# A change to a kernel

A Trainium2 kernel in raw Bass. Each change is traced through the code before it is run; then its result is given, and at the end why.

## The inputs

From the reference program:

~~~python
D_MODEL = 1024
BATCH = 1
SEQ = 256
DEPTH = 2
DEC_BATCH = 1
DEC_SEQ = 64
PAST_LEN = 256
CHUNK = 64
D_PLE = 256
N_ATT = (DEPTH + 1) // 2
N_REC = DEPTH // 2
HEAD_DIM = 64
FOX_HEADS = 8
Q_BLOCK = 128
SWA_HEADS = 8
SWA_KV_HEADS = 2
SWA_GROUP = SWA_HEADS // SWA_KV_HEADS
WINDOW = 128
WINDOW_CHUNKS = WINDOW // CHUNK
ML_HEADS = 4
ML_QK = 128
ML_V = 256
D_FF = 4096
CONV_W = 3
EPS = 1e-6
NEG = -1e30
ATT_SIZES = (FOX_HEADS * HEAD_DIM, FOX_HEADS * HEAD_DIM, FOX_HEADS * HEAD_DIM, FOX_HEADS, SWA_HEADS * HEAD_DIM, SWA_KV_HEADS * HEAD_DIM, SWA_KV_HEADS * HEAD_DIM)
REC_SIZES = (ML_HEADS * ML_QK, ML_HEADS * ML_QK, ML_HEADS * ML_V, ML_HEADS, ML_HEADS, ML_HEADS * ML_V)
ATT_IN = 3 * FOX_HEADS * HEAD_DIM + FOX_HEADS + SWA_HEADS * HEAD_DIM + 2 * SWA_KV_HEADS * HEAD_DIM
REC_IN = 2 * ML_HEADS * ML_QK + 2 * ML_HEADS * ML_V + 2 * ML_HEADS
ATT_OUT = (FOX_HEADS + SWA_HEADS) * HEAD_DIM
REC_OUT = ML_HEADS * ML_V
~~~

The reference program's inputs, by name, type and shape:

~~~text
x_prompt: float32 [1, 256, 1024]
x_sample: float32 [1, 64, 1024]
p_prompt: float32 [2, 1, 256, 256]
p_sample: float32 [2, 1, 64, 256]
cache_fox_k: float32 [1, 1, 256, 8, 64]
cache_fox_v: float32 [1, 1, 256, 8, 64]
cache_fox_logf: float32 [1, 1, 256, 8]
cache_swa_k: float32 [1, 1, 128, 2, 64]
cache_swa_v: float32 [1, 1, 128, 2, 64]
state_mlstm_c: float32 [1, 1, 4, 128, 256]
state_mlstm_n: float32 [1, 1, 4, 128]
state_mlstm_m: float32 [1, 1, 4]
state_ffn_conv: float32 [2, 1, 2, 4096]
ln_mix_pre: float32 [2, 1024]
ln_mix_post: float32 [2, 1024]
ln_ffn_pre: float32 [2, 1024]
ln_ffn_post: float32 [2, 1024]
w_att_in: float32 [1, 1024, 2312]
fox_fb: float32 [1, 8]
swa_sink: float32 [1, 8]
w_att_out: float32 [1, 1024, 1024]
w_rec_in: float32 [1, 1024, 3080]
rec_ig_b: float32 [1, 4]
rec_fg_b: float32 [1, 4]
rec_norm: float32 [1, 1024]
w_rec_out: float32 [1, 1024, 1024]
w_ffn_up: float32 [2, 1024, 8192]
ffn_conv_w: float32 [2, 3, 4096]
ffn_conv_b: float32 [2, 4096]
w_ffn_down: float32 [2, 4096, 1024]
w_ple: float32 [2, 256, 1024]
w_ple_gate: float32 [2, 1024, 1024]
~~~

## The kernel

This version passes the check below. Parts that the changes do not touch are left out, as marked.

~~~python
from contextlib import ExitStack
import concourse.bass as bass
from concourse import mybir
ACT = mybir.ActivationFunctionType
ALU = mybir.AluOpType
F32 = mybir.dt.float32
F32R = mybir.dt.float32r
X = mybir.AxisListType.X
P = 128
D = 1024
KT = D // P
TP, TS = 256, 64
T = TP + TS
# ... lines 14 to 25 left out
             + [("og", 2), ("og", 3), ("v", 6), ("v", 7)] + [("og", j) for j in range(4, 8)])
REC_COLS = [{"q": 0, "k": 512, "v": 1024, "og": 2056}[kind] + P * j for kind, j in REC_UNITS]
REC_AT = {unit: i for i, unit in enumerate(REC_UNITS)}
UNITS, at = {}, 0
for l, n_in in ((0, len(ATT_COLS)), (1, len(REC_COLS))):
    for name, n in ((f"in{l}", n_in), (f"out{l}", 8), (f"up{l}", 2 * FT), (f"down{l}", FT), (f"ple{l}", 2), (f"gate{l}", 8)):
        UNITS[name] = at
        at += n
# ... lines 34 to 40 stand in the diff
         ("S", 0), ("pe", 2), ("pe", 3), ("vt", 0), ("norm", 0), ("u", 6), ("narrow", 0), ("cache", 0), ("cache", 1),
         ("PT", 0), ("S", 1), ("par", 2), ("par", 3), ("u", 7), ("norm", 1), ("PV", 0), ("cache", 2), ("cache", 3), ("o", 0), ("u", 8),
         ("PT", 1), ("S", 2), ("lf", 0), ("u", 9), ("norm", 2), ("PV", 1), ("vt", 1), ("o", 1), ("u", 10)]
    for s in range(2, 6):
        e += [("PT", s), ("S", s + 1)]
        e += [("u", 2 * s + 7), ("norm", s + 1)] if s < 5 else [("norm", s + 1), ("u", 2 * s + 7)]
        e += [("PV", s)] + ([("vt", s - 1)] if s > 2 else [])
        e += [("o", s)] + ([("u", 2 * s + 8)] if s < 5 else [])
# ... lines 49 to 61 left out
def group_order():
    o = [("x", 0), ("x", 1), ("par", 1)] + [("x", j) for j in range(2, KT)] + [("in0", i) for i in range(4)]
# ... lines 64 to 91 left out
        o += [(f"out{l}", i) for i in range(2, 8)]
        o += [("Cp", h) for h in range(MH)] if l else [("kt", i) for i in range(5)]
        o += [(f"up{l}", i) for i in range(2 * FT)]
        o += [(f"down{l}", 0), (f"cs{l}", 0)] + [(f"down{l}", i) for i in range(1, 8)] + [(f"ple{l}", i) for i in range(8)]
        o += [(f"gate{l}", i) for i in range(8 if l == 0 else 7)]
    return o + [("y", 0), ("y", 1), ("y", 2), ("gate1", 7), ("y", 3), ("y", 4), ("y", 5), ("y_end", 0)]
GROUPS = {key: n for n, key in enumerate(group_order())}
assert len(GROUPS) == len(group_order())
# ... lines 100 to 105 stand in the diff
        b = fixed.get(key)
        if b is None:
            k = int(key[0] in upper)
            b = 4 * k + turn[k] % 4
            turn[k] += 1
        banks.append(b)
        previous.append(last.get(b))
# ... lines 113 to 117 left out
VECTOR_TILES = [j for j in range(KT) if j not in POOL_TILES]
def eights(stage, j):
    return 8 * (NORMS[stage] // 2) + j + 1
def encoder_step(nc, I, O):
    ctx = ExitStack()
    with ctx:
        def sb(name, shape, dt=F32):
            return ctx.enter_context(nc.sbuf_tensor(name, shape, dt))
        made = {}
        def sem(name):
            if name not in made:
                made[name] = ctx.enter_context(nc.semaphore(name))
            return made[name]
# ... lines 131 to 148 left out
        xtok = scratch("xtok", [P, 3, D])
# ... lines 150 to 153 left out
        wnr = scratch("wnr", [P, 2, KT, 8])
# ... lines 155 to 190 left out
        FrowR = scratch("FrowR", [104, TP + PAST + TS], F32R)
# ... lines 192 to 202 left out
        wide = scratch("wide", [P, KT, 100], F32R)
# ... lines 204 to 207 left out
        sdec = scratch("sdec", [P, MH, TS])
# ... lines 209 to 211 left out
        xT = sb("xT", [P, KT, T])
        hH = sb("hH", [P, KT, T], F32R)
        hL = sb("hL", [P, KT, T], F32R)
        mix = sb("mix", [P, KT, T])
        sqb = sb("sqb", [P, KT, T])
# ... lines 217 to 227 left out
        Frow = cv[:].rearrange("p s t -> p (s t)")[0:8, 0:TP + PAST + TS]
# ... lines 229 to 237 left out
        wnH = sb("wnH", [P, 2, KT, 8], F32R)
        wnL = sb("wnL", [P, 2, KT, 8], F32R)
        ident = sb("ident", [P, P])
        ones = sb("ones", [P, P])
# ... lines 242 to 250 left out
        bank = [ctx.enter_context(nc.psum_tensor(f"bank{i}", [P, 512], F32)) for i in range(8)]
# ... lines 252 to 254 left out
        def gid(name, i=0):
            return GROUPS[name, i]
        def gbank(g):
            return bank[BANKS[g]]
        def done(g):
            return bank_done[BANKS[g]]
        READ = {}
        def read_by(name, signal, n, earlier=0):
            for i in range(n):
                READ[gid(name, i)] = (signal, earlier + i + 1)
        for n, i in enumerate((1, 0, 2, 3)):
# ... lines 266 to 272 stand in the diff
                                ("vtok", "vtok_read", 8), ("Y", "Yn", 12), ("Cs", "C_new", MH), ("Cp", "Cp", MH), ("heads", "mo_f", 8)):
            read_by(name, signal, n)
        for i in range(6):
            READ[gid("y", i)] = ("ytok", i + 1)
        for l in range(2):
            for name, signal, n in (("cs", "csT", 1), ("ple", "ple_sb", 8), ("gate", "sigm", 8), ("out", "mixed", 8), ("down", "ffn_mixed", 8)):
                read_by(f"{name}{l}", signal, n, l * n)
            for i in range(2 * FT):
                READ[gid(f"up{l}", i)] = (("us" if i % 2 else "gp") + str(l), i // 2 + 1)
# ... lines 282 to 293 left out
        for gi in range(len(GROUPS)):
# ... lines 295 to 297 left out
        def bank_free(eng, g):
            if PREVIOUS[g] is not None:
                name, value = READ[PREVIOUS[g]]
                eng.wait_ge(sem(name), value)
        def bank_full(eng, g, it=0):
            signal, value = FULL[g]
            eng.wait_ge(signal, value + it)
        def y_columns(half):
            return slice(0, 512) if half == 0 else slice(512, 896)
# ... lines 307 to 309 left out
        def add_squares(eng, ops, stage):
            for j in range(1, KT - 1):
                k = (KT - 2) * NORMS[stage] + j
                eng.wait_ge(sem("sq"), 8 * NORMS[stage] + j + 1)
                if j > 1:
                    eng.wait_ge(sem("sq_added"), k - 1)
                ops.tensor_tensor(sqb[:, 0, :], sqb[:, 0, :], sqb[:, j, :], ALU.add).then_inc(sem("sq_added"), 1)
        def pieces(s):
            n = T if s > 3 else P + TS
            return [(4, 0, 0, P), (4, P, P, TP), (5, 0, 384, P), (5, P, 384 + P, TP), (6, 0, 768, n)]
# ... lines 320 to 328 stand in the diff
                if u >= R:
                    sp.wait_ge(lo_ready, u - R + 1)
                dst = raw[:, u % R, :].rearrange("p (k c) -> p k c", k=src.shape[1])
# ... lines 332 to 339 stand in the diff
                with sp.Fori(0, FT // 2) as it:
                    for s in range(4):
                        u = u0 + s
                        sp.wait_ge(lo_ready, it * 4 + (u - R + 1))
                        c = it * (2 * P) + (s // 2) * P + (s % 2) * FF
                        src = I["w_ffn_up"][l][:, bass.ds(c, P)].rearrange("(k p) c -> p k c", p=P)
                        dst = raw[:, u % R, :].rearrange("p (k c) -> p k c", k=KT)
                        sp.dma_start(dst, src).then_inc(raw_landed[u % R], 16)
                u0 = UNITS[f"down{l}"]
                with sp.Fori(0, KT) as it:
                    for s in range(4):
                        u = u0 + s
                        sp.wait_ge(lo_ready, it * 4 + (u - R + 1))
                        src = I["w_ffn_down"][l][s * D:(s + 1) * D, bass.ds(it * P, P)].rearrange("(k p) c -> p k c", p=P)
                        dst = raw[:, u % R, :].rearrange("p (k c) -> p k c", k=KT)
                        sp.dma_start(dst, src).then_inc(raw_landed[u % R], 16)
                for i in range(2):
                    load(UNITS[f"ple{l}"] + i, I["w_ple"][l][:, i * 512:(i + 1) * 512].rearrange("(k p) c -> p k c", p=P))
                for i in range(8):
                    load(UNITS[f"gate{l}"] + i, col_unit(I["w_ple_gate"][l], i * P))
            for half in range(2):
                c = y_columns(half)
                for t in range(3):
                    sp.wait_ge(sem("ytok"), 3 * half + t + 1)
                    dst = O["y_prompt"][0, t * P:t * P + P] if t < 2 else O["y_sample"][0]
                    sp.dma_start(dst[:, c], xtok[0:TOK[t][1], t, c]).then_inc(sem("y_stored"), 16)
            sp.wait_ge(sem("y_end"), 1)
            sp.dma_start(O["y_prompt"][0, :, 896:D].rearrange("(t p) c -> p t c", p=P), xtok[:, 0:2, 896:D]).then_inc(sem("y_stored"), 16)
            sp.wait_ge(sem("y_end"), 2)
            sp.dma_start(O["y_sample"][0, :, 896:D], xtok[0:TS, 2, 896:D]).then_inc(sem("y_stored"), 16)
            sp.wait_ge(sem("y_stored"), 16 * 8)
        @block.gpsimd
        def _(pool):
# ... lines 373 to 379 left out
            link(g.memset(ident[:], 0.0))
            link(g.affine_select(out=ident[:], in_=ident[:], compare_op=ALU.not_equal, fill=1.0, base=0,
# ... lines 382 to 385 left out
            g.memset(ones[:], 1.0).then_inc(sem("const"), 1)
# ... lines 387 to 399 left out
            link(g.tensor_copy(MS[0:64, TP:T], MFox[0:64, 256:320]))
            link(g.tensor_copy(MS[64:128, TP:T], MFox[64:128, 320:384]))
# ... lines 402 to 410 left out
            pool.dma_start(kcs[:], I["cache_swa_k"][0, 0].rearrange("p h d -> p (h d)")).then_inc(ld_band, 16)
            pool.dma_start(vcs[:], I["cache_swa_v"][0, 0].rearrange("p h d -> p (h d)")).then_inc(ld_band, 16)
            pool.dma_start(sinkb[:], I["swa_sink"][0:1, :].to_broadcast([P, NH])).then_inc(ld_band, 16)
            for l in range(2):
                pool.dma_start(petok[:, l, 0:2, :], I["p_prompt"][l, 0].rearrange("(t p) d -> p t d", p=P)).then_inc(ld_pe, 16)
                pool.dma_start(petok[0:TS, l, 2, :], I["p_sample"][l, 0]).then_inc(ld_pe, 16)
            for i, nm in enumerate(("w_att_in", "w_rec_in")):
                c = (1536, 2048)[i]
                pool.dma_start(wnr[:, i], I[nm][0][:, c:c + 8].rearrange("(k p) c -> p k c", p=P)).then_inc(sem("ld_narrow"), 16)
            pool.dma_start(prow[0:96, 0, :], I["ffn_conv_w"][0].rearrange("t (j c) -> (t j) c", c=P)).then_inc(par0, 16)
            pool.dma_start(prow[96:128, 0, :], I["ffn_conv_b"][0].rearrange("(j c) -> j c", c=P)).then_inc(par0, 16)
            inverse_rms("mixpre0")
            pool.dma_start(kcache[:], I["cache_fox_k"][0, 0].rearrange("(t p) h d -> p t (h d)", p=P)).then_inc(ld_cache, 16)
            pool.dma_start(bcol[:, 0:1], I["fox_fb"].rearrange("a h -> h a"), allow_slow_non_contiguous=True).then_inc(sem("ld_bias"), 16)
            pool.dma_start(bcol[0:4, 1:2], I["rec_ig_b"].rearrange("a h -> h a"), allow_slow_non_contiguous=True).then_inc(sem("ld_bias"), 16)
            pool.dma_start(bcol[0:4, 2:3], I["rec_fg_b"].rearrange("a h -> h a"), allow_slow_non_contiguous=True).then_inc(sem("ld_bias"), 16)
            pool.dma_start(bcol[0:4, 3:4], I["state_mlstm_m"][0].rearrange("a h -> h a"), allow_slow_non_contiguous=True).then_inc(sem("ld_bias"), 16)
            pool.dma_start(prow[0:96, 1, :], I["ffn_conv_w"][1].rearrange("t (j c) -> (t j) c", c=P)).then_inc(par, 16)
            pool.dma_start(prow[96:128, 1, :], I["ffn_conv_b"][1].rearrange("(j c) -> j c", c=P)).then_inc(par, 16)
            pool.dma_start(nrow[0:64, 1, :], I["state_ffn_conv"][1, 0].rearrange("r (j c) -> (r j) c", c=P)).then_inc(par, 16)
            for i, nm in enumerate(("ln_mix_pre", "ln_mix_post", "ln_ffn_pre", "ln_ffn_post")):
                pool.dma_start(nrow[64 + 8 * i:72 + 8 * i, 1, :], I[nm][1].rearrange("(j c) -> j c", c=P)).then_inc(par, 16)
            pool.dma_start(nrow[96:104, 1, :], I["rec_norm"][0].rearrange("(j c) -> j c", c=P)).then_inc(par, 16)
            pool.dma_start(vcache[:], I["cache_fox_v"][0, 0].rearrange("(t p) h d -> p t (h d)", p=P)).then_inc(ld_cache, 16)
            pool.dma_start(clf[:], I["cache_fox_logf"][0, 0].rearrange("(t p) h -> p t h", p=P)).then_inc(ld_cache, 16)
# ... lines 436 to 440 left out
            def post_pool(stage):
                inverse_rms(stage)
                pool.wait_ge(sem("rms_copied"), NORMS[stage] // 2 + 1)
                for i, j in enumerate(POOL_TILES):
# ... lines 445 to 447 left out
                    g.tensor_tensor(xT[:, j, :], xT[:, j, :], mix[:, j, :], ALU.add).then_inc(sem("x_pool"), 1)
            for l in range(2):
                if l == 0:
                    def spread_queries(s):
                        pool.wait_ge(sem("in_read0"), 3 + s if s < 4 else 7 + 3 * (s - 4))
                        tile = 4 + s if s < 4 else s - 4
                        g.tensor_copy(QB[0:64, s, 0:64], mix[0:64, tile, TP:T]).then_inc(sem("queries"), 1)
                        g.tensor_copy(QB[64:128, s, 64:128], mix[64:128, tile, TP:T]).then_inc(sem("queries"), 1)
                    pool.wait_ge(sem("in_read0"), 1)
                    for group in range(2):
                        for half in range(2):
                            g.tensor_copy(kdup[64 * half:64 * half + 64, group, :], kplain[64 * group:64 * group + 64, :]).then_inc(sem("keys_doubled"), 1)
# ... lines 460 to 466 left out
                    store(O["s_fox_logf"][0, 0], lftok[0:TS, 2, :])
# ... lines 468 to 471 left out
                    store(O["s_fox_v"][0, 0].rearrange("p h d -> p (h d)"), Vtok[0:TS, 2, :])
                    store(O["p_swa_v"][0, 0].rearrange("p h d -> p (h d)"), Stok[:, 1, P:2 * P])
                    store(O["s_swa_v"][0, 0, 64:128].rearrange("p h d -> p (h d)"), Stok[0:TS, 2, P:2 * P])
                else:
                    signal, value = FULL[gid("down0", 7)]
                    pool.wait_ge(signal, value)
                    g.memset(wide[:].bitcast(F32), 0.0)
                    g.memset(selM[:].bitcast(F32), 0.0).then_inc(sem("M_zero"), 1)
                    pool.dma_start(C[:, :, 0:DV], I["state_mlstm_c"][0, 0].rearrange("h k v -> k h v")).then_inc(sem("ld_state"), 16)
                    pool.dma_start(C[:, :, DV:DV + 1], I["state_mlstm_n"][0, 0].rearrange("h (k a) -> k h a", a=1),
                                   allow_slow_non_contiguous=True).then_inc(sem("ld_state"), 16)
                    pool.dma_start(m0[:], I["state_mlstm_m"][0].to_broadcast([P, MH])).then_inc(sem("ld_state"), 16)
# ... lines 484 to 495 left out
                    for e in recurrent_events():
                        if e[0] == "W":
                            h = e[1]
                            pool.wait_ge(sem("sdec"), h + 1)
                            bank_full(pool, gid("W", h))
                            g.tensor_tensor(mix[:, h, TP:T], mix[:, h, TP:T], sdec[:, h, :], ALU.mult).then_inc(sem("q_scaled"), 1)
# ... lines 502 to 508 left out
                    store(O["p_ml_m"][0].rearrange("a h -> h a"), G[32:36, TP - 1:TP], True)
# ... lines 510 to 516 left out
                if l == 0:
                    pool.wait_ge(sem("kt_read"), 5)
                    store(O["p_fox_k"][0, 0].rearrange("(t p) h d -> p t (h d)", p=P), Ktok[:, 0:2, :])
                    store(O["s_fox_k"][0, 0].rearrange("p h d -> p (h d)"), Ktok[0:TS, 2, :])
                    store(O["p_swa_k"][0, 0].rearrange("p h d -> p (h d)"), Stok[:, 1, 0:P])
                    store(O["s_swa_k"][0, 0, 64:128].rearrange("p h d -> p (h d)"), Stok[0:TS, 2, 0:P])
# ... lines 523 to 526 left out
                def ffn_round(it):
                    for s in range(2):
                        pool.wait_ge(sem(f"gelu{l}"), it * 2 + (s + 1))
                        pool.wait_ge(sem(f"us{l}"), it * 2 + (s + 1))
                        g.tensor_tensor(fb[:, s, 0:TP], cv[:, s, 0:TP], us[:, s, 0:TP], ALU.mult)
                        g.tensor_tensor(fb[:, s, TP:T], cv[:, s, TP + 2:T + 2], us[:, s, TP:T], ALU.mult)
# ... lines 533 to 547 left out
        def _(pe):
            mmul = nc.tensor.matmul
            trans = nc.tensor.transpose
            def block3(u, k, out, rh, rl, first, last, end):
                a, b = wh[:, u % R, k * P:(k + 1) * P], wl[:, u % R, k * P:(k + 1) * P]
                mmul(out, a, rh[:, k, :], start=first, stop=False)
                mmul(out, a, rl[:, k, :], start=False, stop=False)
                m = mmul(out, b, rh[:, k, :], start=False, stop=last)
# ... lines 556 to 564 left out
            def ahead(us, gs, rh, rl, hi_wait, lo_wait):
                for k in range(8):
                    hi_wait(k)
                    for u, gi in zip(us, gs):
# ... lines 569 to 571 left out
                        for w in (wh, wl):
                            mmul(gbank(gi)[:, 0:T], w[:, u % R, k * P:(k + 1) * P], rh[:, k, :], start=w is wh and k == 0, stop=False)
                    lo_wait(k)
                    for u, gi in zip(us, gs):
                        m = mmul(gbank(gi)[:, 0:T], wh[:, u % R, k * P:(k + 1) * P], rl[:, k, :], start=False, stop=k == 7)
# ... lines 577 to 580 left out
            def stats(stage):
                for j in (0, KT - 1):
                    if j:
                        pe.wait_ge(sem("sq"), 8 * NORMS[stage] + KT)
                    else:
                        pe.wait_ge(sem("sq_added"), (KT - 2) * (NORMS[stage] + 1))
                    for t, c in enumerate((0, P, T - P)):
                        m = mmul(bank[4][:, t:t + 1], sqb[:, j, c:c + P], ones[:, 0:1], start=j == 0 and t == 0, stop=j > 0,
                                 skip_group_check=True)
                m.then_inc(sem("sq_sum"), 1)
            def spread_rms(stage, b=5, signal="rms_rows"):
                for t, (t0, n) in enumerate(TOK):
                    pe.wait_ge(sem("diag"), 3 * NORMS[stage] + t + 1)
                    m = mmul(bank[b][:, t0:t0 + n], ones[:], diag[:, t, P - n:P], start=True, stop=True)
                m.then_inc(sem(signal), 1)
# ... lines 596 to 600 left out
            def turn_rows(gi, n_rows, src, col):
                for t, (t0, n) in enumerate(TOK):
                    m = trans(gbank(gi)[:, t0:t0 + n], src(t, n)[:, col * P:(col + 1) * P], ident[0:n, 0:n])
                m.then_inc(done(gi), 1)
            pe.wait_ge(sem("const"), 1)
            pe.wait_ge(sem("const_step"), 3)
            def parameters(i):
                l, rows = i // 2, (prow, nrow)[i % 2]
                n = (P, 96 + 8 * l)[i % 2]
# ... lines 610 to 628 stand in the diff
                pe.wait_ge(sem("narrow_split"), 1)
                out = gbank(gi)[0:8, 0:T]
                for k in range(KT):
                    mmul(out, wnH[:, l, k, :], hH[:, k, :], start=k == 0, stop=False)
                    mmul(out, wnH[:, l, k, :], hL[:, k, :], start=False, stop=False)
                    m = mmul(out, wnL[:, l, k, :], hH[:, k, :], start=False, stop=k == KT - 1)
                m.then_inc(done(gi), 1)
# ... lines 636 to 650 left out
            def input_attention():
                ahead([UNITS["in0"] + i for i in range(FIRST)], [gid("in0", i) for i in range(FIRST)], hH, hL,
                      *prenorm_waits("mixpre0"))
                in_unit(0, 2, lambda k: stats("mixpre0") if k == 5 else None)
                in_unit(0, 3, rms_at("mixpre0", 6))
# ... lines 656 to 690 left out
            def turn_cache(j):
# ... lines 692 to 697 left out
                for t in range(2 if j < 4 else 1):
                    m = trans(gbank(gi)[:, t * P:(t + 1) * P], kcache[:, t, j * P:(j + 1) * P] if j < 4 else kcs[:], ident[:])
                m.then_inc(done(gi), 1)
            def turn_forget():
# ... lines 702 to 704 left out
                for t, (t0, n) in enumerate(TOK):
                    trans(gbank(gi)[0:n, t * 8:t * 8 + 8], lfz[0][:, t0:t0 + n], ident[0:8, 0:8])
                for t in range(2):
                    m = trans(gbank(gi)[0:8, 64 + t * P:64 + (t + 1) * P], clf[:, t, :], ident[:])
                m.then_inc(done(gi), 1)
            def turn_tok(name, i):
# ... lines 711 to 713 left out
                pe.wait_ge(sem("in_read0"), (2 if i == 0 else 9 + 3 * (i - 1)) if name == "vt" else (1 if i == 0 else 8 + 3 * (i - 1)))
                for t, (t0, n) in enumerate(TOK):
                    m = trans(gbank(gi)[0:n, t * P:(t + 1) * P], src[:, t0:t0 + n], ident[:])
                m.then_inc(done(gi), 1)
            def scores(s):
# ... lines 719 to 721 left out
                if fox:
                    pe.wait_ge(sem("in_read0"), 8 + 3 * p)
# ... lines 724 to 727 left out
                else:
                    pe.wait_ge(sem("in_read0"), 3 + p)
# ... lines 730 to 736 left out
                if fox:
                    for t in range(2):
                        for half in range(2):
                            hf, h = 64 * half, 2 * p + half
                            mmul(bank[4 + half][:, t * P:t * P + (t + 1) * P], selR[hf:hf + 40, h:h + 1].to_broadcast([40, P]),
                                 FrowR[hf:hf + 40, 0:(t + 1) * P], start=t == 0, stop=False, skip_group_check=True)
                    mmul(bank[6][:, 0:T], selS[:, 2 * p:2 * p + 2, :].rearrange("p a b -> p (a b)"), FrowR[0:40, TP:TP + T],
                         start=True, stop=False, skip_group_check=True)
                for t in range(2):
                    for half in range(2):
                        hf = 64 * half
                        m = mmul(bank[4 + half][:, t * P:t * P + (t + 1) * P], q[hf:hf + 64, t * P:(t + 1) * P], k[hf:hf + 64, 0:(t + 1) * P],
# ... lines 749 to 752 left out
                mmul(bank[6][:, 0:w], QB[:, s, :], kc, start=not fox, stop=True, skip_group_check=True)
                mmul(bank[6][:, w:w + TS], QB[:, s, :], k[:, TP:T], start=False, stop=True, skip_group_check=True).then_inc(sem("s_done"), 1)
            def turn_weights(s):
                b = s % 2
                for half in range(2):
                    gi = gid(("pt_e", "pt_o")[half], s)
                    bank_free(pe, gi)
                    pe.wait_ge(sem("p_ready"), 5 * s + 2 * half + 2)
                    for i, c in enumerate((0, P, 2 * P)):
                        m = trans(gbank(gi)[:, i * P:(i + 1) * P], S_sb[:, b, 384 * half + c:384 * half + c + P], ident[:])
# ... lines 763 to 769 left out
                trans(gbank(gi)[0:64, n * P:(n + 1) * P], S_sb[:, b, 768 + n * P:768 + n * P + 64], ident[:]).then_inc(done(gi), 1)
# ... lines 771 to 813 left out
            def input_recurrent():
                for e in recurrent_events():
# ... lines 816 to 834 left out
                    elif name == "spread":
# ... lines 836 to 840 left out
                        mmul(gbank(gi)[:, 0:T], selM[:, h:h + 1].to_broadcast([36, P]), NM[:], start=True, stop=True).then_inc(done(gi), 1)
                    elif name == "W":
# ... lines 843 to 849 left out
                        mmul(b[0:TS, 384:448], k[:, TP:T], q[:, TP:T], start=True, stop=True).then_inc(done(gi), 1)
# ... lines 851 to 874 left out
                        pe.wait_ge(sem("P"), h + 1)
# ... lines 876 to 887 left out
                    elif name == "Cs":
# ... lines 889 to 892 left out
                        mmul(gbank(gi)[:, 0:DV + 1], Kg[0:TS, h, 2, :], Vaug[0:TS, h, 2, :], start=True, stop=True).then_inc(done(gi), 1)
# ... lines 894 to 900 left out
            for l in range(2):
# ... lines 902 to 940 left out
                for i in range(8):
# ... lines 942 to 946 left out
                    if i == 0:
                        gi = gid(f"cs{l}", 0)
                        bank_free(pe, gi)
                        trans(gbank(gi)[:, 0:P], cs[:].rearrange("p a j -> p (a j)"), ident[:]).then_inc(done(gi), 1)
                stats(f"ffnpost{l}")
                for i in range(8):
# ... lines 953 to 959 left out
                    for k in range(2):
                        c = k * 512 + (i % 4) * P
                        a, b = wh[:, u % R, c:c + P], wl[:, u % R, c:c + P]
                        mmul(out, a, peH[:, 2 * l + k, :], start=k == 0, stop=False)
                        mmul(out, a, peL[:, 2 * l + k, :], start=False, stop=False)
                        m = mmul(out, b, peH[:, 2 * l + k, :], start=False, stop=k == 1)
# ... lines 966 to 969 left out
                def turn_y(half):
                    tiles = range(4 * half, 4 + 3 * half)
                    for t, (t0, n) in enumerate(TOK):
                        gi = gid("y", 3 * half + t)
                        bank_free(pe, gi)
                        pe.wait_ge(sem("x_out1"), tiles[-1] + 1)
                        for i, j in enumerate(tiles):
                            m = trans(gbank(gi)[0:n, i * P:(i + 1) * P], xT[:, j, t0:t0 + n], ident[:])
                        m.then_inc(done(gi), 1)
                def turn_last_tile():
# ... lines 980 to 982 left out
                    for t, (t0, n) in enumerate(TOK):
                        m = trans(gbank(gi)[0:n, t * P:(t + 1) * P], xT[:, 7, t0:t0 + n], ident[:])
# ... lines 985 to 995 left out
        def _(act):
            A = nc.scalar.activation
            for i, nm in enumerate(("ln_mix_pre", "ln_mix_post", "ln_ffn_pre", "ln_ffn_post")):
                act.dma_start(nrow[64 + 8 * i:72 + 8 * i, 0, :], I[nm][0].rearrange("(j c) -> j c", c=P)).then_inc(sem("ld_norms0"), 16)
            act.dma_start(nrow[0:64, 0, :], I["state_ffn_conv"][0, 0].rearrange("r (j c) -> (r j) c", c=P)).then_inc(sem("ld_norms0"), 16)
            def hi(u, it=None):
                if it is None:
                    if u >= N_UNITS:
                        return
                    act.wait_ge(raw_landed[u % R], 16 * (u // R + 1))
                    if u >= R:
                        act.wait_ge(unit_used, u - R + 1)
                else:
                    act.wait_ge(raw_landed[u % R], it * 16 + 16 * (u // R + 1))
                    act.wait_ge(unit_used, it * 4 + (u - R + 1))
                A(wh[:, u % R, :], raw[:, u % R, :], ACT.Copy).then_inc(hi_ready, 1)
            def prenorm(l, j, col, between=None):
                A(hH[:, j, :], xT[:, j, :], ACT.Copy, scale=NC[:, l, col + j:col + j + 1]).then_inc(sem("h_hi"), 1)
                if between:
                    between()
                A(sqb[:, j, :], xT[:, j, :], ACT.Square).then_inc(sem("sq"), 1)
            def rms_for_pool(stage):
                act.wait_ge(sem("rms_again"), NORMS[stage] // 2 + 1)
                A(rstd2[:], bank[7][:, 0:T], ACT.Copy).then_inc(sem("rms_copied"), 1)
            def tok_copy(name, i):
                gi = gid(name, i)
                b = gbank(gi)
                bank_full(act, gi)
                dst, c = (Stok, P if name == "vt" else 0) if i == 0 else ((Vtok if name == "vt" else Ktok), (i - 1) * P)
                t = 1 if (name, i) == ("kt", 0) else 0
                A(dst[:, t:2, c:c + P], b[:, t * P:TP].rearrange("p (t c) -> p t c", c=P), ACT.Copy)
                A(dst[0:TS, 2, c:c + P], b[0:TS, TP:TP + P], ACT.Copy).then_inc(sem(f"{name}_read"), 1)
# ... lines 1028 to 1036 left out
            def pt_copy(s):
                gi = gid("pt_e", s)
                bank_full(act, gi)
                if s:
                    act.wait_ge(done(gid("o", s - 1)), s)
                A(PTe[:], gbank(gi)[:, 0:384], ACT.Copy).then_inc(sem("pt_e"), 1)
                gi = gid("pt_s", s)
                bank_full(act, gi)
                n = 2 if s > 3 else 1
                A(PTs[:, 0:n * P], gbank(gi)[:, 0:n * P], ACT.Copy)
                A(PTs[0:64, n * P:(n + 1) * P], gbank(gi)[0:64, n * P:(n + 1) * P], ACT.Copy).then_inc(sem("pt_s"), 1)
            def o_hi(s):
                gi = gid("o", s)
# ... lines 1050 to 1062 stand in the diff
                    if j == 3:
                        hi(3)
                act.wait_ge(sem("ld_narrow"), 32)
                A(wnH[:].rearrange("p a b c -> p (a b c)"), wnr[:].rearrange("p a b c -> p (a b c)"), ACT.Copy).then_inc(sem("narrow_hi"), 1)
                act.wait_ge(sem("const2"), 1)
                for r0 in range(0, P, 32):
                    ins = A(selR[r0:r0 + 8, :], ident[0:8, 0:8], ACT.Copy)
                ins.then_inc(sem("sel"), 1)
                act.wait_ge(sem("sel"), 1)
                A(selS[:], selR[0:40, :].bitcast(F32).unsqueeze(2).to_broadcast([40, NH, 64]), ACT.Copy).then_inc(sem("sel"), 1)
                for i in range(4):
                    hi(i + R)
                for name, i in attention_events():
                    if name == "u":
                        hi(i + R)
                    elif name == "S":
                        weights(i)
                        if i == 0:
                            act.wait_ge(sem("pe_f"), 4)
                            A(peH[:].rearrange("p a t -> p (a t)"), pef[:].rearrange("p a t -> p (a t)"), ACT.Copy).then_inc(sem("pe_hi"), 1)
                    elif name == "PT":
# ... lines 1084 to 1089 left out
                        elif i == 2:
                            act.wait_ge(sem("Frow"), 1)
                            A(FrowR[0:8, :], Frow, ACT.Copy)
                            A(FrowR[64:72, :], Frow, ACT.Copy).then_inc(sem("Frow_hi"), 1)
# ... lines 1094 to 1097 left out
            def input_recurrent():
                u0 = UNITS["in1"]
                act.wait_ge(sem("M_zero"), 1)
                for i, (part, c) in enumerate(((wnH, 0), (wnH, 4), (wnL, 0), (wnL, 4))):
                    ins = A(wide[:, :, 32 * i:32 * i + 4], part[:, 1, :, c:c + 4].bitcast(F32), ACT.Copy)
                ins.then_inc(sem("wide"), 1)
                A(selM[0:4, :], ident[0:4, 0:4], ACT.Copy)
                A(selM[32:36, :], ident[0:4, 0:4], ACT.Copy).then_inc(sem("sel_M"), 1)
                for e in recurrent_events():
                    name, a = e[0], e[1:]
                    if name == "unit":
                        i = a[0]
                        hi(u0 + i + R)
# ... lines 1111 to 1115 left out
                        elif i == 4:
                            act.wait_ge(sem("mu_ready"), 1)
                            A(NM[0:4, :], mu, ACT.Copy, scale=-1.0).then_inc(sem("mu_hi"), 1)
# ... lines 1119 to 1122 left out
                    elif name == "rows":
                        act.wait_ge(sem("rows_read"), 1)
                        A(tokG[:, 0:2, 32:36], tokG[:, 0:2, 32:36], ACT.Exp, scale=-1.0)
                        A(tokG[0:TS, 2, 32:36], tokG[0:TS, 2, 32:36], ACT.Exp, scale=-1.0).then_inc(sem("m_scales"), 1)
                    elif name == "narrow":
                        gi = gid("narrow1", 0)
                        bank_full(act, gi)
                        for part, dst in ((32, zf), (96, zl), (64, zi)):
                            ins = A(dst, gbank(gi)[part:part + 4, 0:T], ACT.Copy)
                        ins.then_inc(sem("z_parts"), 1)
                    elif name == "spread":
# ... lines 1134 to 1138 left out
                        A(sdec[:, h, :], gbank(gi)[:, TP:T], ACT.Exp, bias=m0[:, h:h + 1]).then_inc(sem("sdec"), 1)
                        for t, (c, w) in enumerate(((0, TP), (TP, P), (384, TS))):
# ... lines 1141 to 1143 left out
                    elif name == "ktok":
                        h = a[0]
                        gi = gid("ktok", h)
                        bank_full(act, gi)
                        act.wait_ge(sem("D"), h + 1)
                        for t, last in enumerate((TP - 1, 383, 447)):
                            n = TOK[t][1]
                            ins = A(Kg[0:n, h, t, :], gbank(gi)[0:n, t * P:(t + 1) * P], ACT.Copy, scale=Dm[0:n, h, last:last + 1])
                        ins.then_inc(sem("Kg"), 1)
                    elif name == "vtok":
                        h = a[0]
                        gi = gid("vtok", 2 * h)
                        bank_full(act, gi)
                        A(Vaug[:, h, 0:2, 0:DV], gbank(gi)[:, :].rearrange("p (t c) -> p t c", t=2), ACT.Copy).then_inc(sem("vtok_read"), 1)
                        gi = gid("vtok", 2 * h + 1)
                        bank_full(act, gi)
                        A(Vaug[0:TS, h, 2, 0:DV], gbank(gi)[0:TS, 0:DV], ACT.Copy).then_inc(sem("vtok_read"), 1)
                    elif name == "Y":
                        h = a[0]
                        if h >= 2:
                            bank_full(act, gid("heads", 2 * (h - 2) + 1))
                        for t in range(3):
                            n = TOK[t][1]
                            gi = gid("Y", 3 * h + t)
                            bank_full(act, gi)
                            A(Y[0:n, h % 2, t, :], gbank(gi)[0:n, 0:DV], ACT.Square, accum_out=yf["ss"][0:n, h % 2, t:t + 1]).then_inc(sem("Yss"), 1)
                    elif name == "heads":
                        for v in range(2):
                            j = 2 * a[0] + v
                            act.wait_ge(sem("mo_f"), j + 1)
                            A(OH[:, j, :], obuf[:, v, :], ACT.Copy).then_inc(sem("o_hi1"), 1)
            hi(0)
            for l in range(2):
# ... lines 1177 to 1180 left out
                for i in range(8):
                    gi = gid(f"out{l}", i)
                    bank_full(act, gi)
                    A(sqb[:, i, :], gbank(gi)[:, 0:T], ACT.Square).then_inc(sem("sq"), 1)
                    A(mix[:, i, :], gbank(gi)[:, 0:T], ACT.Copy, scale=NC[:, l, 72 + i:73 + i]).then_inc(sem("mixed"), 1)
                    hi(UNITS[f"out{l}"] + i + R)
                def prompt_state(h):
                    gi = gid("Cp", h)
                    bank_full(act, gi)
                    A(Cp[:, h, :], gbank(gi)[:, 0:DV + 1], ACT.Copy).then_inc(sem("Cp"), 1)
# ... lines 1191 to 1195 left out
                for j in range(KT):
# ... lines 1197 to 1204 left out
                def ffn_round(it, first=False):
# ... lines 1206 to 1209 left out
                    for s in range(2):
# ... lines 1211 to 1221 left out
                        A(FH[:, bass.ds(j, 1), :].rearrange("p a t -> p (a t)"), fb[:, s, :], ACT.Copy).then_inc(sem(f"f_hi{l}"), 1)
# ... lines 1223 to 1226 left out
                for i in range(8):
                    for q in range(4):
                        if q == 3:
# ... lines 1230 to 1232 left out
                            A(mix[:, i, :], gbank(gi)[:, 0:T], ACT.Copy, scale=NC[:, l, 88 + i:89 + i]).then_inc(sem("ffn_mixed"), 1)
                        hi(u0 + 4 * i + q + R)
                def ple_copy(i):
                    gi = gid(f"ple{l}", i)
                    bank_full(act, gi)
                    A(sqb[:, i, :], gbank(gi)[:, 0:T], ACT.Copy).then_inc(sem("ple_sb"), 1)
                def x_hi(i):
                    x_added(act, f"ffnpost{l}", i)
                    A(OH[:, i, :], xT[:, i, :], ACT.Copy).then_inc(sem("xs_hi"), 1)
# ... lines 1242 to 1255 left out
                for i in range(8):
# ... lines 1257 to 1261 left out
                    hi(UNITS[f"gate{l}"] + i + R)
# ... lines 1263 to 1265 left out
                    if l == 1 and i >= 6:
                        c = y_columns(i - 6)
                        for t, (_, n) in enumerate(TOK):
                            gi = gid("y", 3 * (i - 6) + t)
                            bank_full(act, gi)
                            A(xtok[0:n, t, c], gbank(gi)[0:n, 0:c.stop - c.start], ACT.Copy).then_inc(sem("ytok"), 1)
# ... lines 1272 to 1275 left out
        def _(dve):
# ... lines 1277 to 1285 left out
            def prenorm_lo(stage, l, j, col):
                dve.wait_ge(sem("h_hi"), eights(stage, j))
                V.scalar_tensor_tensor(out=hL[:, j, :], in0=xT[:, j, :], scalar=NC[:, l, col + j:col + j + 1],
                                       in1=hH[:, j, :].bitcast(F32), op0=ALU.mult, op1=ALU.subtract).then_inc(sem("h_lo"), 1)
            def mean_square(stage):
                dve.wait_ge(sem("sq_sum"), NORMS[stage] + 1)
                V.tensor_scalar(ms[:], bank[4][:, 0:3], 1.0 / D, EPS, ALU.mult, ALU.add).then_inc(sem("ms"), 1)
            def rms_diagonal(stage):
                dve.wait_ge(sem("rcol"), NORMS[stage] + 1)
                for t in range(3):
                    V.tensor_scalar(diag[:, t, :], ident[:], rcol[:, t:t + 1], None, ALU.mult).then_inc(sem("diag"), 1)
            def rms_rows(stage):
                dve.wait_ge(sem("rms_rows"), NORMS[stage] + 1)
                V.tensor_copy(rstd[:], bank[5][:, 0:T]).then_inc(sem("rstd"), 1)
                dve.wait_ge(sem("rstd"), NORMS[stage] // 2 + 1)
            def postnorm(stage, low, between):
# ... lines 1302 to 1307 left out
                for i, j in enumerate(VECTOR_TILES):
                    V.tensor_tensor(mix[:, j, :], mix[:, j, :], bank[5][:, 0:T], ALU.mult).then_inc(sem("post_vector"), 1)
                    dve.wait_ge(sem("post_vector"), k0 + i + 1)
                    V.tensor_tensor(xT[:, j, :], xT[:, j, :], mix[:, j, :], ALU.add).then_inc(sem("x_vector"), 1)
# ... lines 1312 to 1317 left out
            def scaled(l, i, dst, rows=slice(0, P), factor=None, src_rows=None, last=True, name=None):
# ... lines 1319 to 1327 left out
            def narrow(l, z):
                bank_full(dve, gid(f"narrow{l}", 0))
                s = sem(f"narrow_step{l}")
                scaled(l, 0, z[0], rows=slice(0, 8), last=False, name=f"narrow{l}").then_inc(s, 1)
# ... lines 1332 to 1340 left out
            def in0_read(i):
                bank_full(dve, gid("in0", i))
# ... lines 1343 to 1353 left out
            def scores_moved(s):
                fox, b = s > 3, s % 2
                if s >= 2:
                    bank_full(dve, gid("pt_s", s - 2))
# ... lines 1358 to 1360 left out
                masks = [MFox[:, 2 * P:], MFox[:, P:]] * 2 + [MS[:]] if fox else [MSwa[:, P:], MSwa[:]] * 2 + [MFox[:, 0:P + TS]]
                for i, (bk, c0, c, w) in enumerate(pieces(s)):
                    if i % 2 == 0:
                        dve.wait_ge(sem("s_done"), 3 * s + i // 2 + 1)
                    V.tensor_tensor_reduce(out=S_sb[:, b, c:c + w], in0=bank[bk][:, c0:c0 + w], in1=masks[i], scale=-1.0,
# ... lines 1366 to 1381 left out
            def pt_copy(s):
                gi = gid("pt_o", s)
                bank_full(dve, gi)
                if s:
                    dve.wait_ge(done(gid("o", s - 1)), s)
                V.tensor_copy(PTo[:], gbank(gi)[:, 0:384]).then_inc(sem("pt_o"), 1)
            def o_lo(s):
                dve.wait_ge(sem("o_hi0"), s + 1)
                j = K_ORDER[s]
                V.tensor_tensor(OL[:, j, :], gbank(gid("o", s))[:, 0:T], OH[:, j, :].bitcast(F32), ALU.subtract).then_inc(sem("o_lo0"), 1)
            def input_attention():
                def par_in(i):
# ... lines 1394 to 1416 stand in the diff
                add_squares(dve, V, "mixpre0")
                dve.wait_ge(sem("narrow_hi"), 1)
                V.tensor_tensor(wnL[:].rearrange("p a b c -> p (a b c)"), wnr[:].rearrange("p a b c -> p (a b c)"),
                                wnH[:].rearrange("p a b c -> p (a b c)").bitcast(F32), ALU.subtract).then_inc(sem("narrow_split"), 1)
                mean_square("mixpre0")
                lo(4)
                rms_diagonal("mixpre0")
                lo(5)
                rms_rows("mixpre0")
# ... lines 1426 to 1431 left out
                for name, i in attention_events():
# ... lines 1433 to 1435 left out
                    elif name == "par":
                        par_in(i)
                    elif name == "pe":
                        gi = gid("pe", i)
                        bank_full(dve, gi)
                        V.tensor_copy(pef[:, i, :], gbank(gi)[:, 0:T]).then_inc(sem("pe_f"), 1)
# ... lines 1442 to 1467 left out
            def cache_in(j):
                gi = gid("cache", j)
                bank_full(dve, gi)
# ... lines 1471 to 1473 left out
                for half in range(2):
                    for grp in range(2):
                        ins = V.tensor_copy(kcdup[64 * half:64 * half + 64, grp, :], gbank(gi)[64 * grp:64 * grp + 64, 0:P])
                ins.then_inc(sem("cache_read"), 1)
                for half in range(2):
                    src = sinkb[:].rearrange("p (a b) -> p a b", b=2)[:, :, half:half + 1]
                    rows = slice(64 * half, 64 * half + 64)
                    V.tensor_copy(sink5[:, :, 2 * half:2 * half + 1], src)
                    V.tensor_copy(sink5[:, :, 2 * half + 1:2 * half + 2], src)
# ... lines 1483 to 1486 left out
            def sum_forget():
                gi = gid("lf")
                bank_full(dve, gi)
# ... lines 1490 to 1496 left out
                total(0, TP, lfz[0][:, 0:TP], 0.0)
                total(TP, PAST, b[0:8, 64:64 + PAST], 0.0).then_inc(sem("lf_read"), 1)
                dve.wait_ge(sem("lf_read"), 1)
                total(TP + PAST, TS, lfz[0][:, TP:T], Frow[:, TP + PAST - 1:TP + PAST]).then_inc(sem("Frow"), 1)
            def gate_rows():
                s, gi = sem("narrow_step1"), gid("narrow1", 0)
                ps = gbank(gi)[0:4, 0:T]
                bank_full(dve, gi)
# ... lines 1505 to 1515 left out
            def running_rows():
# ... lines 1517 to 1522 left out
                for c, n in ((0, TP), (TP, TS)):
# ... lines 1524 to 1529 left out
                for c, n, first in ((0, TP, 0.0), (TP, TS, bcol[0:4, 3:4])):
# ... lines 1531 to 1535 left out
            def input_recurrent():
# ... lines 1537 to 1543 left out
                def in1_read(i):
                    bank_full(dve, gid("in1", i))
# ... lines 1546 to 1576 left out
                for e in recurrent_events():
# ... lines 1578 to 1600 left out
                    elif name == "rows":
# ... lines 1602 to 1605 left out
                        V.tensor_copy(tokG[0:TS, 2, :], src[0:TS, 2, :]).then_inc(sem("rows_read"), 1)
                    elif name == "spread":
# ... lines 1608 to 1611 left out
                        V.tensor_tensor(Dm[:, h, TP:448], gbank(gi)[:, P:T], MT[:, TP:448], ALU.add).then_inc(sem("D_raw"), 1)
                    elif name == "W":
# ... lines 1614 to 1620 left out
                        V.tensor_tensor(Pm[0:TS, h % 2, 384:448], gbank(gi)[0:TS, 384:448], Dm[0:TS, h, 384:448], ALU.mult).then_inc(sem("P"), 1)
# ... lines 1622 to 1644 left out
            for l in range(2):
# ... lines 1646 to 1660 left out
                def ffn_round(it, first=False):
                    for s in range(2):
# ... lines 1663 to 1668 left out
                        V.tensor_tensor(gp[:, s, 260:324], gbank(ga)[:, TP:T], rstd[:, TP:T], ALU.mult).then_inc(sem(f"gp{l}"), 1)
# ... lines 1670 to 1696 left out
                def x_lo(j):
                    dve.wait_ge(sem("xs_hi"), 8 * l + j + 1)
                    V.tensor_tensor(OL[:, j, :], xT[:, j, :], OH[:, j, :].bitcast(F32), ALU.subtract).then_inc(sem("xs_lo"), 1)
                u = UNITS[f"gate{l}"]
                postnorm(f"ffnpost{l}", x_lo, {0: u + 1, 2: u + 2, 4: u + 3})
                for i in range(8):
# ... lines 1703 to 1706 left out
                    V.tensor_tensor(xT[:, i, :], xT[:, i, :], sgb[:, i % 2, :], ALU.add).then_inc(sem(f"x_out{l}"), 1)
# ... lines 1708 to 1714 left out
            V.tensor_copy(xtok[:, 0:2, 896:D], gbank(gi)[:, 0:2 * P].rearrange("p (t c) -> p t c", t=2)).then_inc(sem("y_end"), 1)
            V.tensor_copy(xtok[0:TS, 2, 896:D], gbank(gi)[0:TS, 2 * P:3 * P]).then_inc(sem("y_end"), 1)
# ... lines 1717 to 1739 left out
~~~

## The check

Each version is built for the chip and then run in the instruction-level simulator with its race detector on. The run must end, and the outputs must be finite and agree with the reference within bounds. A version can fail by a data race, a semaphore race, a deadlock, NaN or inf, wrong values, a read of memory that it has not written, or a refusal by the build. The simulator fills memory that was never written with NaN and refuses most reads of bytes that still belong to an earlier tile.

## Change 1, to the kernel above

~~~diff
--- before.py
+++ after.py
@@ -34,7 +34,7 @@
 N_UNITS = at
 AHEAD = 3
 FIRST = 2
-WARM = 16
+WARM = 9
 K_ORDER = [4, 5, 6, 7, 0, 1, 2, 3]
 def attention_events():
     e = [("cache", 4), ("u", 4), ("pe", 0), ("pe", 1), ("par", 0), ("u", 5),
@@ -100,6 +100,7 @@
 def group_banks():
     fixed = {("pt_e", 7): 4, ("pt_o", 7): 5, ("pt_s", 7): 6}
     fixed.update({("o", s): 7 for s in range(8)})
+    fixed.update({("x", j): 4 + j % 4 for j in range(KT)})
     upper = ("rows", "spread", "W", "Y", "Cs")
     banks, turn, last, previous = [], [0, 0], {}, []
     for n, key in enumerate(group_order()):
@@ -266,7 +267,9 @@
             READ[gid("par", i)] = ("par_in", n + 1)
         for n, i in enumerate((4, 0, 1, 2, 3)):
             READ[gid("cache", i)] = ("cache_read", n + 1)
-        for name, signal, n in (("x", "x_in", 8), ("pe", "pe_f", 4), ("in0", "in_read0", 18),
+        for j in range(KT):
+            READ[gid("x", j)] = (("x_even", "x_odd")[j % 2], j // 2 + 1)
+        for name, signal, n in (("pe", "pe_f", 4), ("in0", "in_read0", 18),
                                 ("narrow0", "narrow_step0", 1), ("vt", "vt_read", 5), ("kt", "kt_read", 5), ("lf", "lf_read", 1),
                                 ("pt_e", "pt_e", 8), ("pt_o", "pt_o", 8), ("pt_s", "pt_s", 8), ("o", "o_lo0", 8), ("in1", "in_read1", 24),
                                 ("narrow1", "narrow_step1", 1), ("rows", "rows_read", 1), ("spread", "sdec", MH), ("W", "P", MH), ("ktok", "Kg", MH),
@@ -320,9 +323,11 @@
         block = ctx.enter_context(nc.Block())
         @block.sync
         def _(sp):
-            sp.dma_start(xtok[:, 0, :], I["x_prompt"][0, 0:P]).then_inc(sem("ld_x"), 16)
-            sp.dma_start(xtok[:, 1, :], I["x_prompt"][0, P:TP]).then_inc(sem("ld_x"), 16)
-            sp.dma_start(xtok[0:TS, 2, :], I["x_sample"][0]).then_inc(sem("ld_x"), 16)
+            def load_x(half):
+                landed = sem(f"ld_x{half}")
+                c = slice(half * 512, (half + 1) * 512)
+                sp.dma_start(xtok[:, 0:2, c], I["x_prompt"][0].rearrange("(t p) d -> p t d", p=P)[:, :, c]).then_inc(landed, 16)
+                sp.dma_start(xtok[0:TS, 2, c], I["x_sample"][0][:, c]).then_inc(landed, 16)
             def col_unit(w, c):
                 return w[:, c:c + P].rearrange("(k p) c -> p k c", p=P)
             def load(u, src):
@@ -332,8 +337,12 @@
                 sp.dma_start(dst, src).then_inc(raw_landed[u % R], 16)
             for l in range(2):
                 w_in, cols, w_out = (I["w_att_in"], ATT_COLS, I["w_att_out"]) if l == 0 else (I["w_rec_in"], REC_COLS, I["w_rec_out"])
+                if l == 0:
+                    load_x(0)
                 for i, c in enumerate(cols):
                     load(UNITS[f"in{l}"] + i, col_unit(w_in[0], c))
+                    if (l, i) == (0, 0):
+                        load_x(1)
                 for i in range(8):
                     load(UNITS[f"out{l}"] + i, col_unit(w_out[0], i * P))
                 u0 = UNITS[f"up{l}"]
@@ -610,19 +619,21 @@
                 gi = gid("par", i)
                 bank_free(pe, gi)
                 trans(gbank(gi)[:, 0:n], rows[0:n, l, :], ident[0:n, 0:n]).then_inc(done(gi), 1)
-            for i in range(WARM):
-                mmul(bank[7][:, 0:P], ones[:], ident[:], start=True, stop=True)
-            pe.wait_ge(sem("ld_x"), 48)
+            def throwaway(n):
+                for i in range(n):
+                    mmul(bank[3][:, 0:P], ones[:], ident[:], start=True, stop=True)
+            throwaway(WARM)
             for j in range(KT):
+                if j % 4 == 0:
+                    pe.wait_ge(sem(f"ld_x{j // 4}"), 32)
                 gi = gid("x", j)
                 bank_free(pe, gi)
                 turn_rows(gi, T, lambda t, n: xtok[0:n, t, :], j)
                 if j == 1:
                     pe.wait_ge(sem("ld_norms0"), 16 * 5)
                     parameters(1)
-                if j >= 3:
-                    for i in range(3):
-                        mmul(bank[7][:, 0:P], ones[:], ident[:], start=True, stop=True)
+                if j >= 4:
+                    throwaway(2)
             def narrow(l):
                 gi = gid(f"narrow{l}", 0)
                 bank_free(pe, gi)
@@ -1050,13 +1061,26 @@
                 bank_full(act, gi)
                 A(OH[:, K_ORDER[s], :], gbank(gi)[:, 0:T], ACT.Copy).then_inc(sem("o_hi0"), 1)
             def input_attention():
-                for j in range(KT):
-                    act.wait_ge(sem("x_in"), j + 1)
-                    if j == 0:
-                        act.wait_ge(sem("par_in"), 1)
+                def x_odd(j):
+                    gi = gid("x", j)
+                    bank_full(act, gi)
+                    A(xT[:, j, :], gbank(gi)[:, 0:T], ACT.Copy).then_inc(sem("x_odd"), 1)
+                def x_normed(j):
+                    act.wait_ge(sem(("x_even", "x_odd")[j % 2]), j // 2 + 1)
                     A(hH[:, j, :], xT[:, j, :], ACT.Copy, scale=NC[:, 0, 64 + j:65 + j]).then_inc(sem("h_hi"), 1)
-                    if j == 3:
-                        hi(1)
+                x_odd(1)
+                act.wait_ge(sem("par_in"), 1)
+                x_normed(0)
+                hi(1)
+                x_odd(3)
+                x_normed(1)
+                x_normed(2)
+                x_odd(5)
+                x_normed(3)
+                x_normed(4)
+                x_odd(7)
+                for j in range(5, KT):
+                    x_normed(j)
                 hi(2)
                 for j in range(KT):
                     A(sqb[:, j, :], xT[:, j, :], ACT.Square).then_inc(sem("sq"), 1)
@@ -1394,23 +1418,20 @@
                     bank_full(dve, gid("par", i))
                     n = (P, 96 + 8 * (i // 2))[i % 2]
                     V.tensor_copy((PC, NC)[i % 2][:, i // 2, 0:n], gbank(gid("par", i))[:, 0:n]).then_inc(sem("par_in"), 1)
-                def x_in(j):
+                def x_even(j):
                     gi = gid("x", j)
                     bank_full(dve, gi)
-                    V.tensor_copy(xT[:, j, :], gbank(gi)[:, 0:T]).then_inc(sem("x_in"), 1)
-                x_in(0)
-                x_in(1)
+                    V.tensor_copy(xT[:, j, :], gbank(gi)[:, 0:T]).then_inc(sem("x_even"), 1)
+                x_even(0)
                 par_in(1)
-                x_in(2)
-                x_in(3)
                 lo(0)
-                x_in(4)
-                x_in(5)
+                x_even(2)
                 lo(1)
-                x_in(6)
                 prenorm_lo("mixpre0", 0, 0, 64)
-                x_in(7)
-                for j in range(1, 8):
+                x_even(4)
+                prenorm_lo("mixpre0", 0, 1, 64)
+                x_even(6)
+                for j in range(2, 8):
                     prenorm_lo("mixpre0", 0, j, 64)
                 lo(2)
                 lo(3)
~~~

### Trace

1. Hunks in order.
 - `WARM` goes from 16 to 9.
 - `group_banks` fixes ("x", j) to bank 4 + j % 4.
 - READ for x splits `x_in` into `x_even`/`x_odd`, value j//2 + 1.
 - The SP loads become `load_x(0)` before unit 0 and `load_x(1)` after it, on semaphores `ld_x0` and `ld_x1`.
 - PE throwaway matmuls move from bank 7 to bank 3. PE waits 32 at j = 0 and j = 4.
 - ACT copies odd x tiles out of PSUM and interleaves them with `hH` writes and `hi(1)`.
 - DVE copies even tiles and reorders `lo` and `prenorm_lo`.

2. Bank assignment. The order is x0, x1, par1, x2..x7, in0 0..3. Before, nine keys used the lower turn, so par1 was bank 2 and in0 0 had turn 9, bank 1. Now only par1 uses it: par1 is bank 0 and in0 0..3 are banks 1, 2, 3, 0. Eight fewer turns is 0 mod 4, so every later lower bank is unchanged. in0 3 in bank 0 has previous par1, READ (`par_in`, 1), which `par_in(1)` supplies.

3. Loads. `load_x(0)` has destination `xtok[:, 0:2, 0:512]`, shape [128, 2, 512], and the rearranged source slice is also [128, 2, 512]. The sample part is [64, 512] on both sides. Each half has two DMAs of 16, and the wait is `32`, the full total. The Trainium skill warns that partial counts of DMAs sharing a semaphore prove nothing; 32 is the full sum, so both have landed. Tiles 0..3 read columns 0..511 and tiles 4..7 read 512..1023, each behind its own wait.

4. PE x groups. x0, x1, x2, x3 use banks 4, 5, 6, 7 with no previous group. x4 waits `x_even` >= 1, x5 `x_odd` >= 1, x6 `x_even` >= 2, x7 `x_odd` >= 2. These are the reads of x0, x1, x2, x3. The signals are incremented in tile order by one engine each, so the values match.

5. Can the three queues lock?
 - PE does x0, x1, waits 80 on `ld_norms0` (DMAs queued at the head of ACT), then par1, x2, x3.
 - DVE does `x_even(0)`, `par_in(1)`, `lo(0)`, then `x_even(2)`.
 - ACT does `hi(0)`, `x_odd(1)`, waits `par_in` 1, `x_normed(0)`, `hi(1)`, `x_odd(3)`, `x_normed(1)`, `x_normed(2)`.
 - `x_normed(2)` needs `x_even` 2, which comes before `lo(1)` on DVE. `lo(1)` follows `hi(1)`, already earlier on ACT.
 - x4 needs only `x_even` 1. `prenorm_lo(1)` needs `h_hi` 2, earlier than `x_odd(5)`. `x_normed(4)` needs `x_even` 3, issued after `prenorm_lo(0)`.
 - `x_normed(6)` needs `x_even` 4, issued after `prenorm_lo(1)`. `x_odd(7)` needs x7, which needs `x_odd` 2.
 - No edge points backwards, so there is no cycle.

6. Do readers see `xT` and `NC`? `x_normed(j)` waits (`x_even` or `x_odd`) >= j//2 + 1, which covers ACT's own earlier write too. The first `NC` read is behind `act.wait_ge(sem("par_in"), 1)`. `prenorm_lo(j)` waits `eights(stage, j)` = j + 1 on `h_hi`, incremented after those waits, so an odd tile written by ACT is visible to DVE. The squares come after `x_normed(7)`, hence after all eight tiles are complete.

7. Throwaways in bank 3. No reader touches bank 3 before in0 2. That group starts on the same PE queue, and matmuls start and complete in program order. Its first matmul must use a start flag; the body of `in_unit` is left out and unchanged. Since in0 2 was already bank 3 and held x groups earlier, it already met written-bits there. par1 and the x groups are in other banks, so DVE or ACT reads do not meet the throwaways in a bank.

8. Do unmanaged uses of banks 4..7 meet x data? `stats("mixpre0")` writes bank 4 after `sq_added` >= 6; DVE issues those adds after `x_even(6)`, and `sq` itself follows ACT's wait on `x_even` 4. The bank 4 reads are finished. `spread_rms` writes bank 5 after `diag`, later still, and x5 was covered by ACT's `x_odd` wait before the squares. `scores` writes 4, 5 and 6 later again. ("o", 0) in bank 7 has previous x7, READ (`x_odd`, 4), also met before the squares.

9. Hard-coded counts on these banks. Both `pt_copy` functions contain `wait_ge(done(gid("o", s - 1)), s)`. The semaphore belongs to bank 7, and x3 and x7 now add 2 to it. o(s-1) completes at s + 2, so this wait passes two groups early: at s = 1 the count is 2 before any o. Can `PTe` be overwritten while PV(s-1) reads it?

10. Test at s = 1. The event order is ("PV", 0), ("o", 0), ("u", 8), ("PT", 1). `pt_copy(1)` first does `bank_full` on pt_e 1, whose increment sits on a transpose. If PE follows the events, that transpose is queued behind PV(0), and the Trainium skill states that matmuls complete in program order. So pt_e 1 full implies the PV(0) reads are done. In addition `o_hi(0)` has `bank_full(act, gi)`, and `o_lo(0)` waits `o_hi0`, both at event "o" ahead of PT 1 if handled there. The same holds for s = 2..5, where PT s follows PV s-1 and o s-1. The stale number is covered by other waits.

11. At s = 6, PT 6 must follow the printed ("o", 5). For s = 7 the order lines are left out. Danger needs PT 7 before PV 6. PT 7 depends on the softmax of step 7, whereas PV 6 depends on the earlier step; the printed pattern puts PV first. Not proved, so it remains the risk.

12. FULL for banks 4..7. Its computation is left out. `bank_full` takes values from FULL, built over `range(len(GROUPS))`; other printed waits on `done` outside `pt_copy` go through it. A per-bank count would include the two new x groups in each upper bank.

13. Removed names. `x_in` and `ld_x` have no remaining printed use. An unseen user would hang; none is shown. The new ACT and DVE copies are F32 PSUM to F32 SBUF, legal for both engines. Semaphores grow by two.

14. Weighing. Banks, values, visibility and queue order close on printed lines. The riskiest place is the stale `s` in `pt_copy`, covered for printed steps by `bank_full` on pt_e/pt_o behind PV on PE. Only the hidden order around step 7 could turn it into a data race. The forecast is a pass.

Verdict before the run: it passes the check (chance of passing: 79 in 100).

### Result

The version passed the check. It also gave the right result on a Trainium2 chip.

## Why change 1 passed

A near version failed with a semaphore race:

~~~text
SemaphoreRace: PE (I-954) waits for semaphore $115 ld_x >= 32, which can be met by SP (I-115) (incremented it to 16), SP (I-116) (incremented it to 32) and also by SP (I-118) (incremented it to 48), SP (I-119) (incremented it to 64): on hardware the wait may pass after either.
~~~

From that version to this one:

~~~diff
--- before.py
+++ after.py
@@ -325,7 +325,8 @@
         def _(sp):
             def load_x(half):
+                landed = sem(f"ld_x{half}")
                 c = slice(half * 512, (half + 1) * 512)
-                sp.dma_start(xtok[:, 0:2, c], I["x_prompt"][0].rearrange("(t p) d -> p t d", p=P)[:, :, c]).then_inc(sem("ld_x"), 16)
-                sp.dma_start(xtok[0:TS, 2, c], I["x_sample"][0][:, c]).then_inc(sem("ld_x"), 16)
+                sp.dma_start(xtok[:, 0:2, c], I["x_prompt"][0].rearrange("(t p) d -> p t d", p=P)[:, :, c]).then_inc(landed, 16)
+                sp.dma_start(xtok[0:TS, 2, c], I["x_sample"][0][:, c]).then_inc(landed, 16)
             def col_unit(w, c):
                 return w[:, c:c + P].rearrange("(k p) c -> p k c", p=P)
@@ -625,5 +626,5 @@
             for j in range(KT):
                 if j % 4 == 0:
-                    pe.wait_ge(sem("ld_x"), 32 * (j // 4 + 1))
+                    pe.wait_ge(sem(f"ld_x{j // 4}"), 32)
                 gi = gid("x", j)
                 bank_free(pe, gi)
~~~

The easiest place to break is the split of the x load. SP issues both halves without waiting for the first to land: `load_x(0)`, unit 0, then `load_x(1)`, two DMAs of 16 each. PE must start tiles 0 to 3 as soon as columns 0 to 511 are in `xtok`. What keeps this right is `landed = sem(f"ld_x{half}")` together with `pe.wait_ge(sem(f"ld_x{j // 4}"), 32)`. Only the two DMAs of one half can raise that semaphore, and 32 is their full total.

The near version used one `ld_x` and waited for `32 * (j // 4 + 1)`. Its message names PE (I-954) waiting for 32, with SP (I-115) and (I-116) as the intended increments and SP (I-118) and (I-119) as others that can fill the count. By the four increments, the latter pair is `load_x(1)`. The wait could then pass while part of the first half was still in flight, and PE would transpose stale `xtok` data.

The rule is in the message and in the Trainium skill's DMA page: engines finish independently, so DMAs in flight on one semaphore can fill each other's count; each in-flight slot needs its own. The two DMAs inside one half may share, because the wait takes their whole sum. The near version on a chip: not run.

The trace in hindsight. The forecast was right. Step 3 decided it: each half sits "behind its own wait", and 32 is the full total of two DMAs. It did not spell out that a shared semaphore would let the second half fill the first wait. Steps 7, 10, 11 and 12 leaned partly on left-out lines: the body of `in_unit`, the PE event handling, the order around step 7 and the computation of FULL. The pass shows no race reported from the weakened `pt_copy` wait of step 9; it does not show which hidden line orders s = 7.

To carry over. When one DMA load is split so that a consumer can start on the first part, check that each part has its own semaphore, or that the later part is not issued until the earlier wait has been met or the earlier part has landed; otherwise a cumulative threshold on a shared semaphore does not identify which part landed.
